# A change to a kernel

A Trainium2 kernel in raw Bass. Each change is traced through the code before it is run; then its result is given, and at the end why.

## The inputs

From the reference program:

~~~python
D_MODEL = 1024
BATCH = 1
SEQ = 256
DEPTH = 1
EPS = 1e-6
ROPE_THETA = 10000.0
Q_BLOCK = 128
A_HEADS = 8
A_HEAD_DIM = 64
A_WIDTH = A_HEADS * A_HEAD_DIM
MOBA_BLOCK = 256
MOBA_TOPK = 3
B_HEADS = 8
B_NOPE = 64
B_ROPE = 32
B_QK = B_NOPE + B_ROPE
B_V = 64
B_Q_RANK = 384
B_KV_RANK = 256
B_WIDTH = B_HEADS * B_V
D_FF = 4 * D_MODEL
IN_SPLITS = (A_WIDTH, A_WIDTH, A_WIDTH, B_Q_RANK, B_KV_RANK, B_ROPE, D_MODEL, D_MODEL)
IN_WIDTH = sum(IN_SPLITS)
kernel_name = "hybrid_gated_moba_mla_block"
_drawn_inputs = setup_inputs
def setup_inputs(seed: int = 0) -> dict:
    key = jax.random.key(seed)
    ks = jax.random.split(key, 15)
    def dense(k, fan_in, shape):
        return jax.random.normal(k, shape, jnp.float32) * fan_in ** -0.5
    def gain(k, shape):
        return 1.0 + 0.02 * jax.random.normal(k, shape, jnp.float32)
    return {
        "x": jax.random.normal(ks[0], (BATCH, SEQ, D_MODEL), jnp.float32),
        "g_mix": gain(ks[1], (DEPTH, D_MODEL)),
        "w_in": dense(ks[2], D_MODEL, (DEPTH, D_MODEL, IN_WIDTH)),
        "b_gate": 0.02 * jax.random.normal(ks[3], (DEPTH, 2, D_MODEL), jnp.float32),
        "g_cq": gain(ks[4], (DEPTH, B_Q_RANK)),
        "w_q_up": dense(ks[5], B_Q_RANK, (DEPTH, B_Q_RANK, B_HEADS * B_QK)),
        "g_ckv": gain(ks[6], (DEPTH, B_KV_RANK)),
        "w_kv_up": dense(ks[7], B_KV_RANK, (DEPTH, B_KV_RANK, B_HEADS * (B_NOPE + B_V))),
        "w_o_a": dense(ks[8], A_WIDTH, (DEPTH, A_WIDTH, D_MODEL)),
        "w_o_b": dense(ks[9], B_WIDTH, (DEPTH, B_WIDTH, D_MODEL)),
        "w_out": dense(ks[10], D_MODEL, (DEPTH, D_MODEL, D_MODEL)),
        "g_mlp": gain(ks[11], (DEPTH, D_MODEL)),
        "w_ff1": dense(ks[12], D_MODEL, (DEPTH, D_MODEL, D_FF)),
        "w_ff2": dense(ks[13], D_FF, (DEPTH, D_FF, D_MODEL)),
        "g_final": gain(ks[14], (D_MODEL,)),
    }
def setup_inputs(seed=0):
    import zlib
    import numpy as np
    out = dict(_drawn_inputs(seed))
    spreads = {}
    factors = {'g_mix': 8.0, 'b_gate': 8.0, 'g_cq': 8.0, 'g_ckv': 8.0, 'g_mlp': 9.054, 'g_final': 8.278}
    for name, (base, spread) in spreads.items():
        noise = np.random.default_rng([zlib.crc32(name.encode()), seed]).standard_normal(out[name].shape)
        drawn = base * np.exp(spread * noise) if base else spread * noise
        out[name] = jnp.asarray(drawn.astype(out[name].dtype))
    for name, factor in factors.items():
        out[name] = (out[name] * factor).astype(out[name].dtype)
    return out
~~~

## The kernel

This version passes the check below. Parts that the changes do not touch are left out, as marked.

~~~python
from contextlib import ExitStack
import numpy as np
import concourse.bass as bass
from concourse import mybir
F32 = mybir.dt.float32
F32R = mybir.dt.float32r
BF16 = mybir.dt.bfloat16
ALU = mybir.AluOpType
ACT = mybir.ActivationFunctionType
AX_X = mybir.AxisListType.X
P = 128
SEQ, D = 256, 1024
TT = SEQ // P
KT = D // P
A_HEADS, A_DIM = 8, 64
# ... lines 16 to 21 stand in the diff
ROPE_THETA = 10000.0
SCALE_A = float(A_DIM) ** -0.5
SCALE_B = float(B_QK) ** -0.5
MASKED = -3.0e38
ROOT_D = float(D) ** 0.5
QUART = 256
HALF = 512
COL_QA, COL_KA, COL_VA = 0, A_WIDTH, 2 * A_WIDTH
COL_CQ = 3 * A_WIDTH
COL_CKV = COL_CQ + Q_RANK
CKV_W = KV_RANK + B_ROPE
COL_GATE = COL_CKV + CKV_W
CQ, CKV, KA, QA, VA, QB0, QB1, KVB0, KVB1, GATE0 = range(10)
NGATE = 2 * D // HALF
CHUNKS = GATE0 + NGATE
SHAPE = {CQ: (Q_RANK, KT), CKV: (CKV_W, KT), KA: (HALF, KT), QA: (HALF, KT), VA: (HALF, KT),
         QB0: (4 * B_QK, 3), QB1: (4 * B_QK, 3), KVB0: (HALF, 2), KVB1: (HALF, 2)}
SHAPE.update({GATE0 + n: (HALF, KT) for n in range(NGATE)})
SLOTS = 4
SLOT_W = 2048
UNITS_OF = {}
_u = 0
for _c in range(CHUNKS):
    _n = 2 if SHAPE[_c][1] == KT else 1
# ... lines 46 to 48 left out
U_WO = _u
# ... lines 50 to 54 left out
GROUPS = [(path, t, range(h, h + (4 >> t))) for path in range(2) for t in range(TT)
# ... lines 56 to 61 left out
S_BANK = 4
S_HALF = HALF // 2
O_GROUP = [max(g for g in range(NG) if GROUPS[g][:2] == (path, t)) for path in range(2) for t in range(TT)]
T_BANK = (6, 4)
O_BANK = 7
QK_BANK = (7, 4, 5, 6)
# ... lines 68 to 82 left out
def rope_tables(dim):
    half = dim // 2
# ... lines 85 to 87 left out
    c = np.concatenate([cos, cos], axis=1).reshape(TT, P, dim).transpose(1, 0, 2)
    s = np.concatenate([-sin, sin], axis=1).reshape(TT, P, dim).transpose(1, 0, 2)
    return np.ascontiguousarray(np.stack([c, s], axis=1))
def hybrid_block(nc, x, g_mix, w_in, b_gate, g_cq, w_q_up, g_ckv, w_kv_up, w_o_a, w_o_b, w_out,
# ... lines 92 to 100 left out
    with ExitStack() as ctx:
        def sb(name, shape, dt):
            return ctx.enter_context(nc.sbuf_tensor(name, shape, dt))
        def sem(name):
            return ctx.enter_context(nc.semaphore(name))
# ... lines 106 to 113 left out
        qkT_b = sb("qkT_b", [P, 2, 8, SEQ], F32)
        rows = sb("rows", [P, 4, HALF], F32)
        prob = sb("prob", [P, 4, HALF], F32)
        k_rope = sb("k_rope", [P, TT, B_ROPE], F32)
        k_tmp = sb("k_tmp", [P, 2, B_ROPE], F32)
        tab_a = sb("tab_a", [P, 2, TT, A_DIM], F32)
        tab_b = sb("tab_b", [P, 2, TT, B_ROPE], F32)
# ... lines 121 to 134 left out
        with ExitStack() as mixer:
# ... lines 136 to 138 left out
            qkT_a = mixer.enter_context(nc.sbuf_tensor("qkT_a", [P, 2, 4, SEQ], F32))
# ... lines 140 to 143 left out
        ps = ctx.enter_context(nc.psum_tensor("ps", [P, 8, HALF], F32))
# ... lines 145 to 149 left out
        g_mlp_row = qkT_b[:, 1, 0:4, :].rearrange("p a b -> p (a b)")
        g_fin_row = qkT_b[:, 1, 4:8, :].rearrange("p a b -> p (a b)")
        oT_hi = lat_hi[:, :, :].rearrange("p (path k) s -> p path k s", path=2)
        oT_lo = lat_lo[:, :, :].rearrange("p (path k) s -> p path k s", path=2)
# ... lines 154 to 157 left out
        left_raw = [rows[:, 2 * p:2 * p + 2, :].rearrange("p a b -> p (a b)") for p in range(2)]
        p1_copy, v_sum, q_sum = t3_raw[:, 0, :], t3_raw[:, 1, :], t24_raw[:, 0, :]
        final_rows = qkT_b[:, 0, :, :].rearrange("p (t a) b -> p t (a b)", t=TT)
# ... lines 161 to 168 left out
        grow_landed = sem("grow_landed")
        first_landed = [sem(f"first_landed{u}") for u in range(2)]
        raw_landed = [sem(f"raw_landed{s}") for s in range(SLOTS)]
        out_stored = sem("out_stored")
        zeroed = sem("zeroed")
        const_ready = sem("const_ready")
        whi_ready = sem("whi_ready")
        wlo_ready = sem("wlo_ready")
        chunk_half = sem("chunk_half")
        w2_used = sem("w2_used")
        x_turned = sem("x_turned")
        xT_hi_done = sem("xT_hi_done")
        xT_lo_done = sem("xT_lo_done")
        chunk_done = sem("chunk_done")
        act_read = sem("act_read")
        ssq_done = sem("ssq_done")
        var_done = sem("var_done")
        rstd_done = sem("rstd_done")
        lat_rows = sem("lat_rows")
        latT = sem("latT")
        latT_hi = sem("latT_hi")
        latT_lo = sem("latT_lo")
        rope_part = sem("rope_part")
# ... lines 192 to 197 stand in the diff
        max_ready = sem("max_ready")
        p_ready = sem("p_ready")
        p_turned = sem("p_turned")
        pT_ready = sem("pT_ready")
        pv_done = sem("pv_done")
        rrow_ready = sem("rrow_ready")
        p_scaled = sem("p_scaled")
        oT_hi_done = sem("oT_hi_done")
        oT_lo_done = sem("oT_lo_done")
        gate_lin = sem("gate_lin")
        gate_done = sem("gate_done")
        y_done = sem("y_done")
        m_part = sem("m_part")
        m_rows = sem("m_rows")
        m_turned = sem("m_turned")
        mT_hi = sem("mT_hi")
        mT_lo = sem("mT_lo")
        mix_done = sem("mix_done")
        res_done = sem("res_done")
        h_rows = sem("h_rows")
        h_turned = sem("h_turned")
        hT_hi = sem("hT_hi")
        hT_lo = sem("hT_lo")
# ... lines 221 to 247 left out
        fin_scaled = sem("fin_scaled")
        fin_gain = sem("fin_gain")
        fin_sum = sem("fin_sum")
        fin_ssq = sem("fin_ssq")
        fin_eps = sem("fin_eps")
        fin_rstd = sem("fin_rstd")
        gfin_ready = sem("gfin_ready")
        fin_rows = sem("fin_rows")
        fin_rows_act = sem("fin_rows_act")
        out_stored_act = sem("out_stored_act")
        ACT_READ = {CQ: (lat_rows, 2), CKV: (lat_rows, 4), VA: (act_read, 2), QB0: (rows_act, 2),
                    QB1: (rows_act, 4), KVB0: (rows_act, 6), KVB1: (rows_act, 8)}
        DVE_READ = {CKV: (krope_done, 2), KA: (rows_dve, 2), QA: (rows_dve, 4), QB0: (rows_dve, 6),
                    QB1: (rows_dve, 8)}
        DVE_READ.update({GATE0 + q: (gate_lin, TT * (q + 1)) for q in range(NGATE)})
        def used(u):
            for c in range(CHUNKS):
                first, n, _ = UNITS_OF[c]
                if first <= u < first + n:
                    if u < first + n - 1:
                        return chunk_half, 1 + sum(UNITS_OF[b][1] == 2 for b in range(c))
                    return chunk_done, TT * (c + 1)
            if u < U_OUT:
                return y_done, 4 + u - U_WO + 1
# ... lines 272 to 277 stand in the diff
            for c in range(CHUNKS):
                first, n, kts = UNITS_OF[c]
                if first <= u < first + n:
                    k0, w = (u - first) * kts, SHAPE[c][0]
                    if c in (QB0, QB1):
                        return w_q_v[:, :, (c - QB0) * w:(c - QB0 + 1) * w]
                    if c in (KVB0, KVB1):
                        return w_kv_v[:, :, (c - KVB0) * w:(c - KVB0 + 1) * w]
                    col = {CQ: COL_CQ, CKV: COL_CKV, KA: COL_KA, QA: COL_QA, VA: COL_VA}.get(
                        c, COL_GATE + (c - GATE0) * HALF)
                    return w_in_v[:, k0:k0 + kts, col:col + w]
            if u < U_OUT:
                n, path = divmod(u - U_WO, 2)
                return w_o_v[path][:, :, n * HALF:(n + 1) * HALF]
            n, k = divmod(u - U_OUT, 2)
            return w_out_v[:, 4 * k:4 * k + 4, n * HALF:(n + 1) * HALF]
        def unit_width(u):
            if u >= U_FF:
                return SLOT_W
            s = unit_source(u).shape
            return s[1] * s[2]
        block = ctx.enter_context(nc.Block())
        @block.sync
        def _(sp):
            def load_unit(u):
                s, src = u % SLOTS, unit_source(u)
                dst = raw[:, s, 0:unit_width(u)].rearrange("p (k n) -> p k n", k=src.shape[1])
                if u >= SLOTS:
                    sp.wait_ge(wlo_ready, 2 * (u - SLOTS) + 2)
                sp.dma_start(dst, src).then_inc(raw_landed[s], 16)
            def load_first(u, h):
                src = unit_source(u)
                dst = raw[:, u, 0:unit_width(u)].rearrange("p (k n) -> p k n", k=src.shape[1])
                k = slice(2 * h, 2 * h + 2)
                sp.dma_start(dst[:, k, :], src[:, k, :]).then_inc((first_landed[u], raw_landed[u])[h], 16)
# ... lines 313 to 371 left out
        def _(pool):
# ... lines 373 to 389 left out
            def inverse_root(src, dst, w, width, rest=EPS):
                pool.tensor_scalar(var[:, dst:dst + w], src, 1.0 / width, rest, ALU.mult,
# ... lines 392 to 394 left out
                pool.tensor_tensor(rstd[:, dst:dst + w], var[:, dst:dst + w], neg_half[:, 0:w],
# ... lines 396 to 398 left out
            def scaled(src, dst, factor):
                pool.tensor_scalar(rstd[:, dst:dst + TT], rstd[:, src:src + TT], factor, None,
# ... lines 401 to 451 left out
        def _(act):
            def copy(dst, src, scale=1.0):
                return nc.scalar.activation(dst, src, ACT.Copy, scale=scale)
            def high(u, h):
                s, w = u % SLOTS, unit_width(u) // 2
                if u < 2:
                    act.wait_ge((first_landed[u], raw_landed[u])[h], 16)
                elif h == 0:
                    act.wait_ge(raw_landed[s], 16 * (u // SLOTS + 1))
                    if u >= SLOTS:
                        act.wait_ge(*used(u - SLOTS))
                copy(whi[:, s, h * w:(h + 1) * w], raw[:, s, h * w:(h + 1) * w]).then_inc(whi_ready, 1)
            def high_unit(u):
                high(u, 0)
                high(u, 1)
            def squares(src, n, col, junk):
                nc.scalar.activation(junk, src, ACT.Square, accum_out=ssq[:, col:col + 1]).then_inc(ssq_done, 1)
            def chunk(c, t):
                act.wait_ge(chunk_done, TT * c + t + 1)
                return ps[:, 2 * (c % 2) + t, 0:SHAPE[c][0]]
            def qkT_copy(e):
                act.wait_ge(qk_turned, e + 1)
                bank = QK_BANK[e % 4]
                src = ps[:, bank, :].rearrange("p (b s) -> p b s", b=4)
                if e < 4:
                    which, t = 1 - e // 2, e % 2
# ... lines 478 to 489 stand in the diff
                    r = rstd[:, N_CKV + t:N_CKV + t + 1]
                    h = 4 * (c - KVB0)
                    copy(v_b[:, t, h * B_V:(h + 4) * B_V].rearrange("p (h n) -> p h n", h=4),
                         src[:, :, B_NOPE:B_NOPE + B_V], r)
                else:
# ... lines 495 to 501 stand in the diff
            act.dma_start(grow[:, :], g_mix[0].rearrange("(k p) -> k p", p=P)).then_inc(gmix_landed, 16)
            act.wait_ge(zeroed, 4)
            nc.scalar.activation(rrow[:, 0, 0:TT], neg_half[:, :], ACT.Exp)
            high(0, 0)
            act.wait_ge(gains_turned, 1)
            copy(gcol[:, 0:KT], ps[:, G_BANK, 0:KT]).then_inc(gcol_ready, 1)
            act.wait_ge(gcol_ready, 1)
            def x_high(k0, k1):
                for k in range(k0, k1):
                    if k % 2 == 0:
                        act.wait_ge(x_turned, k // 2 + 1)
                    copy(xT_hi[:, k, :], ps[:, 4 + k // 2, (k % 2) * SEQ:(k % 2 + 1) * SEQ],
                         gcol[:, k:k + 1]).then_inc(xT_hi_done, 1)
            x_high(0, 4)
            high(0, 1)
            high(1, 0)
            x_high(4, 8)
            high(1, 1)
            for i in range(len(X_PARTS)):
                act.wait_ge(x_landed[i], 16)
            for t in range(TT):
                squares(xs[:, t, :], D, N_MIX + t, rows[:, 2 * t:2 * t + 2, :].rearrange("p a b -> p (a b)"))
                high_unit(2 + t)
            high_unit(4)
            act.wait_ge(rstd_done, RSTD_MIX)
            for t in range(TT):
                copy(cq_rows[:, t, :], chunk(CQ, t), rstd[:, N_MIX + t:N_MIX + t + 1]).then_inc(lat_rows, 1)
            act.wait_ge(lat_rows, 2)
            for t in range(TT):
                squares(cq_rows[:, t, :], Q_RANK, N_CQ + t, prob[:, 2 + t, 0:Q_RANK])
            high_unit(5)
            high_unit(6)
            for t in range(TT):
                copy(ckv_rows[:, t, :], chunk(CKV, t)[:, 0:KV_RANK],
                     rstd[:, N_MIX + t:N_MIX + t + 1]).then_inc(lat_rows, 1)
            act.wait_ge(lat_rows, 4)
            for t in range(TT):
                squares(ckv_rows[:, t, :], KV_RANK, N_CKV + t, prob[:, 2 + t, 0:KV_RANK])
            high_unit(7)
            act.wait_ge(gains_turned, 2)
            copy(gcol[:, KT:KT + 5], ps[:, GLAT_BANK, 0:5]).then_inc(gcol_ready, 1)
            act.wait_ge(gcol_ready, 2)
            for k in range(5):
                if k % 2 == 0:
                    act.wait_ge(latT, k // 2 + 1)
                copy(lat_hi[:, k, :], ps[:, 4 + k // 2, (k % 2) * SEQ:(k % 2 + 1) * SEQ],
# ... lines 548 to 557 left out
            for t in range(TT):
                copy(v_a[:, t, :], chunk(VA, t), rstd[:, N_MIX + t:N_MIX + t + 1]).then_inc(act_read, 1)
# ... lines 560 to 566 left out
            up_both(KVB0)
# ... lines 568 to 570 left out
            def exps(g):
                path, t, heads = GROUPS[g]
                keys = P * (t + 1)
# ... lines 574 to 576 left out
                for i, h in enumerate(heads):
                    col = g % 2 * S_HALF + i // 2 * keys
                    e = nc.scalar.activation(prob[:, g % 2, i * keys:(i + 1) * keys],
                                             ps[:, S_BANK + i % 2, col:col + keys], ACT.Exp,
                                             bias=negmax[:, g, i:i + 1],
                                             accum_out=rowsum[:, 2 * path + t, h:h + 1])
# ... lines 583 to 589 left out
            def oT_high(j):
                path, t = divmod(j, 2)
                act.wait_ge(pv_done, O_GROUP[j] + 1)
                copy(oT_hi[:, path, :, t * P:(t + 1) * P],
                     ps[:, O_BANK, :].rearrange("p (b s) -> p b s", b=4)).then_inc(oT_hi_done, 1)
            def pT_copy(g):
# ... lines 596 to 598 left out
                copy(prob[:, 2 + g % 2, :], ps[:, T_BANK[g % 2], :]).then_inc(pT_ready, 1)
            up_both(KVB1)
# ... lines 601 to 621 left out
            def turned_high(j, done, ready, t, half, scale=1.0):
                act.wait_ge(done, j + 1)
                copy(xT_hi[:, 4 * half:4 * half + 4, t * P:(t + 1) * P],
# ... lines 625 to 634 left out
            def res_squares(i, done, col):
                act.wait_ge(done, i + 1)
                t, n = divmod(i, 2)
                squares(xs[:, t, n * HALF:(n + 1) * HALF], HALF, col + i, prob[:, i, :])
# ... lines 639 to 651 left out
            def relu(c, p):
                act.wait_ge(u_done, c * 2 + p + 1)
                nc.scalar.activation(prob[:, p, :], ps[:, 4 + p, :], ACT.Relu).then_inc(u_act, 1)
# ... lines 655 to 658 left out
            def high_w1(c, p):
                s, w = ff_landed(c, p), SLOT_W // 2
                act.wait_ge(u_done, c * 2 + p - 1)
                for h in range(2):
                    copy(whi[:, s, h * w:(h + 1) * w], raw[:, s, h * w:(h + 1) * w]).then_inc(w1_hi, 1)
            def high_blocks(c, p):
                s, w = ff_landed(c, 2 + p), SLOT_W // 2
                act.wait_ge(w2_used, c * 2 + p - 1)
                copy(whi[:, s, w:], raw[:, s, w:]).then_inc(w2_hi, 1)
                act.wait_ge(t1_summed[p], c * 16)
                copy(whi[:, s, 0:w], raw[:, s, 0:w]).then_inc(w2_hi, 1)
            def high_t24(c, p):
                act.wait_ge(t24_ready, c * 2 + p - 1)
                copy(t24_hi[p], t24_raw[:, :, :].rearrange("p a b -> p (a b)")).then_inc(w2_hi, 1)
            def high_t3(c, p):
                act.wait_ge(t3_summed[p], c * 16)
                copy(t3_hi[p], t3_raw[:, p, :]).then_inc(w2_hi, 1)
            def high_last(p):
                s, w = ff_landed(FAST, 2 + p), SLOT_W // 2
                act.wait_ge(w2_used, FAST * 2 + p - 1)
                for h in range(2):
                    copy(whi[:, s, h * w:(h + 1) * w], raw[:, s, h * w:(h + 1) * w]).then_inc(last_hi, 1)
            def relu_square(c, p):
                act.wait_ge(u_done, c * 2 + p + 1)
                nc.scalar.activation(prob[:, p, :], ps[:, U_BANK, :], ACT.Relu).then_inc(u_act, 1)
                act.wait_ge(u_act, c * 2 + p + 1)
                nc.scalar.activation(rows[:, 2 * p + 1, :], prob[:, p, :], ACT.Square).then_inc(u_sq, 1)
            def lefts_high(c, p):
                act.wait_ge(w2_used, c * 2 + p - 1)
                act.wait_ge(s_part, c * 6 + 3 * p - 3)
                copy(left_hi_of[p][:, 0:LEFTS], left_raw[p][:, 0:LEFTS]).then_inc(left_hi, 1)
            def u_high(p):
                act.wait_ge(u_sq, FAST * 2 + p + 1)
                act.wait_ge(w2_used, FAST * 2 + p - 1)
                copy(left_hi_of[p][:, HALF:], left_raw[p][:, HALF:]).then_inc(uT_hi_done, 1)
# ... lines 694 to 717 left out
            copy(lat_hi[:, 0:4, 0:P], ps[:, 6, :].rearrange("p (b s) -> p b s", b=4)).then_inc(uT_hi_done, 1)
# ... lines 719 to 723 left out
            copy(lat_hi[:, 0:4, P:2 * P], ps[:, 7, :].rearrange("p (b s) -> p b s", b=4)).then_inc(uT_hi_done, 1)
# ... lines 725 to 735 left out
            copy(p1_copy, ps[:, P1, :]).then_inc(p1_read, 1)
# ... lines 737 to 739 left out
            def final_act(t, n):
# ... lines 741 to 746 left out
                copy(final_rows[:, t, cols], final_rows[:, t, cols],
                     rstd[:, N_FIN + t:N_FIN + t + 1]).then_inc(fin_rows_act, 1)
            res_squares(0, fin_res, SSQ_FIN)
            res_squares(1, fin_res, SSQ_FIN)
            final_act(0, 0)
            res_squares(2, fin_res, SSQ_FIN)
            act.wait_ge(ssq_done, 13)
            nc.scalar.activation(var[:, 10:11], ssq[:, SSQ_FIN + 2:SSQ_FIN + 3], ACT.Copy,
                                 bias=D * EPS).then_inc(fin_eps, 1)
            act.wait_ge(fin_res, 4)
            squares(xs[:, 1, HALF:HALF + QUART], QUART, SSQ_FIN + 3, prob[:, 3, 0:QUART])
            final_act(0, 1)
            final_act(1, 0)
            act.wait_ge(fin_rows_act, 3)
            act.dma_start(out_v[:, 1, 0:HALF], final_rows[:, 1, 0:HALF]).then_inc(out_stored_act, 16)
        @block.vector
        def _(dve):
            def low(u, h):
                s, w = u % SLOTS, unit_width(u) // 2
                dve.wait_ge(whi_ready, 2 * u + h + 1)
                nc.vector.tensor_tensor(wlo[:, s, h * w:(h + 1) * w], raw[:, s, h * w:(h + 1) * w],
                                        whi[:, s, h * w:(h + 1) * w].bitcast(F32),
                                        ALU.subtract).then_inc(wlo_ready, 1)
            def low_unit(u):
                low(u, 0)
                low(u, 1)
            def chunk(c, t):
# ... lines 774 to 780 stand in the diff
                shape = dict(h=heads)
                a = tmp_a.rearrange("p (h n) -> p h n", **shape)
                b = tmp_b.rearrange("p (h n) -> p h n", **shape)
                cos, sin = bcast(tab[:, 0, t, :], heads), bcast(tab[:, 1, t, :], heads)
                nc.vector.scalar_tensor_tensor(out=a, in0=src, scalar=r, in1=cos, op0=ALU.mult, op1=ALU.mult)
                nc.vector.scalar_tensor_tensor(out=b[:, :, 0:half], in0=src[:, :, half:dim], scalar=r,
                                               in1=sin[:, :, 0:half], op0=ALU.mult, op1=ALU.mult)
                nc.vector.scalar_tensor_tensor(out=b[:, :, half:dim], in0=src[:, :, 0:half], scalar=r,
                                               in1=sin[:, :, half:dim], op0=ALU.mult,
# ... lines 790 to 795 stand in the diff
                    src = chunk(c, t).rearrange("p (h n) -> p h n", h=A_HEADS)
                    col = (N_MIX if c == KA else R_QA) + t
                    slot = 2 * (c - KA) + t
                    rotate(src, rows[:, slot, :].rearrange("p (h n) -> p h n", h=A_HEADS), tab_a, t,
                           rstd[:, col:col + 1], A_HEADS, A_DIM, prob[:, 0, :],
                           prob[:, 1, :], rows_dve, slot)
            def rotate_qb(c):
                for t in range(TT):
# ... lines 804 to 818 stand in the diff
            def x_low(k0, k1):
                for k in range(k0, k1):
                    dve.wait_ge(xT_hi_done, k // 2 * 2 + 2)
                    nc.vector.scalar_tensor_tensor(out=xT_lo[:, k, :],
                                                   in0=ps[:, 4 + k // 2, (k % 2) * SEQ:(k % 2 + 1) * SEQ],
                                                   scalar=gcol[:, k:k + 1], in1=xT_hi[:, k, :].bitcast(F32),
                                                   op0=ALU.mult, op1=ALU.subtract).then_inc(xT_lo_done, 1)
            x_low(0, 4)
            low(0, 1)
            low(1, 0)
            x_low(4, 8)
            low(1, 1)
            for u in range(2, 7):
                low_unit(u)
            dve.wait_ge(tab_landed, 32)
            dve.wait_ge(rstd_done, RSTD_MIX)
            for t in range(TT):
                dve.wait_ge(lat_rows, 3 + t)
                rotate(chunk(CKV, t)[:, KV_RANK:CKV_W].rearrange("p (h n) -> p h n", h=1),
                       k_rope[:, t:t + 1, :], tab_b, t, rstd[:, N_MIX + t:N_MIX + t + 1], 1, B_ROPE,
                       k_tmp[:, 0, :], k_tmp[:, 1, :], krope_done, t)
            low_unit(7)
            dve.wait_ge(gcol_ready, 2)
            for k in range(5):
                dve.wait_ge(latT_hi, min(k // 2 * 2 + 2, 5))
                nc.vector.scalar_tensor_tensor(out=lat_lo[:, k, :],
                                               in0=ps[:, 4 + k // 2, (k % 2) * SEQ:(k % 2 + 1) * SEQ],
                                               scalar=gcol[:, KT + k:KT + k + 1],
                                               in1=lat_hi[:, k, :].bitcast(F32),
                                               op0=ALU.mult, op1=ALU.subtract).then_inc(latT_lo, 1)
            low_unit(8)
            rotate_a(KA)
            low_unit(9)
            low_unit(10)
            dve.wait_ge(rstd_done, RSTD_QA)
            rotate_a(QA)
            low_unit(11)
            low_unit(12)
            low_unit(13)
            dve.wait_ge(rstd_done, RSTD_QB)
            rotate_qb(QB0)
            low_unit(14)
# ... lines 861 to 867 stand in the diff
                n = len(heads)
                top = negmax[:, 2 * pair:2 * pair + 2, 0:n]
                dve.wait_ge(scored, pair + 1)
                nc.vector.tensor_reduce(top.rearrange("p g (j b) -> p b (g j)", b=2) if n == 4 else
                                        top.rearrange("p g b -> p b g"),
                                        ps[:, S_BANK:S_BANK + 2, :].rearrange("p b (j k) -> p b j k", j=n),
                                        AX_X, ALU.max, negate=True).then_inc(max_ready, 1)
            def p_scale(g):
                path, t, heads = GROUPS[g]
                keys, n = P * (t + 1), len(heads)
                r = rrow[:, 2 * path + t, heads[0]:heads[0] + n]
                dve.wait_ge(p_ready, g + 1)
                nc.vector.reciprocal(r, rowsum[:, 2 * path + t, heads[0]:heads[0] + n]).then_inc(rrow_ready, 1)
                dve.wait_ge(rrow_ready, g + 1)
                p = prob[:, g % 2, :].rearrange("p (h k) -> p h k", h=n)
                nc.vector.tensor_tensor(p, p, r.unsqueeze(2).broadcast_to([P, n, keys]),
                                        ALU.mult).then_inc(p_scaled, 1)
            def oT_low(j):
                path, t = divmod(j, 2)
                dve.wait_ge(oT_hi_done, j + 1)
                nc.vector.tensor_tensor(oT_lo[:, path, :, t * P:(t + 1) * P],
                                        ps[:, O_BANK, :].rearrange("p (b s) -> p b s", b=4),
                                        oT_hi[:, path, :, t * P:(t + 1) * P].bitcast(F32),
                                        ALU.subtract).then_inc(oT_lo_done, 1)
            def gate_rows(q):
                for t in range(TT):
                    g = gates[:, t, q * HALF:(q + 1) * HALF]
# ... lines 895 to 901 stand in the diff
                if 2 * pair - 1 in O_GROUP:
                    oT_low(O_GROUP.index(2 * pair - 1))
                p_scale(2 * pair)
                p_scale(2 * pair + 1)
                low_unit(U_GATE + AHEAD + 1 + pair)
                if pair % 2 == 1:
                    if pair == 1:
                        dve.wait_ge(bias_landed, 32)
                    gate_rows(pair // 2)
            oT_low(3)
            low_unit(U_GATE + AHEAD + 1 + PAIRS)
            gate_rows(NGATE - 1)
            def gated(i):
                t, n = divmod(i, 2)
                if i:
                    dve.wait_ge(m_rows, i)
                for path in range(2):
                    q = 2 * path + n
                    dve.wait_ge(gate_done, TT * q + t + 1)
                    dve.wait_ge(y_done, 2 * i + path + 1)
                    m = nc.vector.scalar_tensor_tensor(out=prob[:, path, :],
                                                       in0=gates[:, t, q * HALF:(q + 1) * HALF],
                                                       scalar=1.0, in1=ps[:, Y_BANK[i] + path, :],
                                                       op0=ALU.add, op1=ALU.mult)
                m.then_inc(m_part, 1)
                dve.wait_ge(m_part, i + 1)
                nc.vector.tensor_tensor(rows[:, i, :], prob[:, 0, :], prob[:, 1, :], ALU.add)\
# ... lines 929 to 949 left out
            def residual(i, done, ready):
                t, n = divmod(i, 2)
                dve.wait_ge(done, i + 1)
                xr = xs[:, t, n * HALF:(n + 1) * HALF]
                nc.vector.tensor_tensor(xr, ps[:, ROW_BANK[i], :], xr, ALU.add).then_inc(ready, 1)
            def h_norm(t):
# ... lines 956 to 959 left out
                nc.vector.scalar_tensor_tensor(out=rows[:, 2 * t:2 * t + 2, :].rearrange("p a b -> p (a b)"),
# ... lines 961 to 1023 left out
            def left_sums(c, p):
# ... lines 1025 to 1027 left out
                nc.vector.tensor_tensor(r[:, S3:S1 + 1, :], r[:, A11:A22 + 1:2, :], bcast(r[:, A21, :], 2),
# ... lines 1029 to 1074 left out
            def square(c, p):
                dve.wait_ge(u_act, c * 2 + p + 1)
                nc.vector.scalar_tensor_tensor(out=prob[:, 2 + p, :], in0=ps[:, 4 + p, :], scalar=0.0,
                                               in1=prob[:, p, :], op0=ALU.max, op1=ALU.mult)\
# ... lines 1079 to 1149 left out
            nc.vector.scalar_tensor_tensor(out=prob[:, 0, 0:QUART], in0=tail, scalar=1.0, in1=tail,
# ... lines 1151 to 1161 left out
        def _(pe):
            def product(dst, a_hi, a_lo, b_hi, b_lo, start, stop):
                nc.tensor.matmul(dst, a_hi, b_hi, start=start, stop=False)
                nc.tensor.matmul(dst, a_hi, b_lo, start=False, stop=False)
                return nc.tensor.matmul(dst, a_lo, b_hi, start=False, stop=stop)
            def turn(bank, srcs, width, done):
                for b, src in enumerate(srcs):
                    m = nc.tensor.transpose(ps[0:width, bank, b * P:(b + 1) * P], src, ident[:, :])
                m.then_inc(done, 1)
            def blocks(ap, w=P):
                return [ap[:, b * w:(b + 1) * w] for b in range(4)]
            def proj(c, k):
                first, n, kts = UNITS_OF[c]
                w, kn = SHAPE[c]
                u = first + k // kts
                if k % kts == 0:
                    pe.wait_ge(wlo_ready, 2 * u + (1 if kts % 2 == 0 else 2))
                elif kts % 2 == 0 and k % kts == kts // 2:
                    pe.wait_ge(wlo_ready, 2 * u + 2)
                if k == 0 and c - 2 in ACT_READ:
                    pe.wait_ge(*ACT_READ[c - 2])
                if k == 0 and c - 2 in DVE_READ:
                    pe.wait_ge(*DVE_READ[c - 2])
                up = QB0 <= c <= KVB1
                a_hi, a_lo, k0 = (lat_hi, lat_lo, 0 if c < KVB0 else 3) if up else (xT_hi, xT_lo, 0)
                for t in range(TT):
                    m = product(ps[:, 2 * (c % 2) + t, 0:w],
                                a_hi[:, k0 + k, t * P:(t + 1) * P], a_lo[:, k0 + k, t * P:(t + 1) * P],
                                whi[:, u % SLOTS, k % kts * w:(k % kts + 1) * w],
                                wlo[:, u % SLOTS, k % kts * w:(k % kts + 1) * w],
                                k == 0, k == kn - 1)
                    if k == kn - 1:
                        m.then_inc(chunk_done, 1)
                if k % kts == kts - 1 and k < kn - 1:
                    m.then_inc(chunk_half, 1)
            def proj_all(c, start=0, end=None):
                for k in range(start, SHAPE[c][1] if end is None else end):
# ... lines 1199 to 1209 stand in the diff
                pe.wait_ge(lat_rows, 4)
                tiles = [cq_rows[:, :, k * P:(k + 1) * P] for k in range(3)] + \
                        [ckv_rows[:, :, k * P:(k + 1) * P] for k in range(2)]
                turn(4, [tiles[k][:, t, :] for k in (0, 1) for t in range(TT)], P, latT)
                turn(5, [tiles[k][:, t, :] for k in (2, 3) for t in range(TT)], P, latT)
                turn(6, [tiles[k][:, t, :] for k in (4,) for t in range(TT)], P, latT)
            pe.wait_ge(warm_ready, 1)
            for _ in range(WARM_UP):
                nc.tensor.matmul(ps[:, 0, 0:P], warm[:, :], warm[:, :], start=True, stop=True)
            def turn_x(b):
                turn(4 + b, [xs[:, t, k * P:(k + 1) * P] for k in (2 * b, 2 * b + 1) for t in range(TT)],
                     P, x_turned)
            pe.wait_ge(const_ready, 3)
            pe.wait_ge(gmix_landed, 16)
            nc.tensor.transpose(ps[:, G_BANK, 0:KT], grow[:, :], ident[0:KT, 0:KT]).then_inc(gains_turned, 1)
            for b in range(2):
                pe.wait_ge(x_landed[b], 16)
                turn_x(b)
            for _ in range(REWARM):
                nc.tensor.matmul(ps[:, 0, 0:P], warm[:, :], warm[:, :], start=True, stop=True)
            for k in range(KT):
                if k == 3:
                    pe.wait_ge(x_landed[2], 16)
# ... lines 1233 to 1252 left out
            proj_all(QB0)
            proj_all(QB1)
            turn_qk(4)
            turn_qk(5)
            proj_all(KVB0)
            turn_qk(6)
            turn_qk(7)
            proj_all(KVB1)
            def masks(pair):
                t = GROUPS[2 * pair][1]
                keys = P * (t + 1)
                if pair == 0:
                    pe.wait_ge(qkT_ready, 11)
                else:
                    pe.wait_ge(pT_ready, 2 * pair)
                n = HALF // keys
                for b in range(2):
                    dst = ps[:, S_BANK + b, :].rearrange("p (j k) -> p j k", j=n)[:, :, t * P:keys]
                    nc.tensor.matmul(dst, ident_h[:, :], bcast(causal[:, :], n), start=True, stop=False,
                                     skip_group_check=True)
            def scores(pair):
                path, t, _ = GROUPS[2 * pair]
                keys = P * (t + 1)
# ... lines 1276 to 1290 stand in the diff
                if g == 0:
                    pe.wait_ge(qkT_ready, 12)
                elif g % 2 == 0:
                    pe.wait_ge(pT_ready, g - 1)
                turn(T_BANK[g % 2], blocks(prob[:, g % 2, :]), P, p_turned)
            def values(g):
                path, t, heads = GROUPS[g]
                pe.wait_ge(pT_ready, g + 1)
                if g == 0:
                    pe.wait_ge(act_read, 2)
                if g == NG // 2:
                    pe.wait_ge(rows_act, 8)
                if g - 1 in O_GROUP:
                    pe.wait_ge(oT_lo_done, O_GROUP.index(g - 1) + 1)
                v = (v_a, v_b)[path]
                for i in range(0, len(heads), 2):
                    for kb in range(t + 1):
                        for j in (i, i + 1):
                            h, b = heads[j], j * (t + 1) + kb
                            m = nc.tensor.matmul(ps[h % 2 * 64:h % 2 * 64 + 64, O_BANK, h // 2 * P:(h // 2 + 1) * P],
                                                 v[:, kb, h * 64:(h + 1) * 64],
                                                 prob[:, 2 + g % 2, b * P:(b + 1) * P],
                                                 start=(kb == 0), stop=(kb == t))
                m.then_inc(pv_done, 1)
            for slot in range(NGATE * KT):
                if slot in (1, 2):
                    turn_qk(6 + 2 * slot)
                    turn_qk(7 + 2 * slot)
                if slot in SCORE_SLOT:
                    masks(SCORE_SLOT.index(slot))
                if slot in VALUE_SLOT:
                    g = 2 * VALUE_SLOT.index(slot)
                    values(g)
                    values(g + 1)
                if slot in SCORE_SLOT:
                    scores(SCORE_SLOT.index(slot))
                if slot in TURN_SLOT:
                    g = 2 * TURN_SLOT.index(slot)
                    turn_p(g)
                    turn_p(g + 1)
                proj(GATE0 + slot // KT, slot % KT)
            def mixer_out(i):
                t, n = divmod(i, 2)
                for path in range(2):
                    u = U_WO + 2 * n + path
                    if t == 0:
                        pe.wait_ge(wlo_ready, 2 * u + 2)
                    if path == 0:
# ... lines 1339 to 1345 left out
                    for k in range(4):
                        m = product(ps[:, Y_BANK[i] + path, :], oT_hi[:, path, k, t * P:(t + 1) * P],
                                    oT_lo[:, path, k, t * P:(t + 1) * P],
# ... lines 1349 to 1351 left out
            def turn_m(i):
# ... lines 1353 to 1355 left out
                turn(4 + i, blocks(rows[:, i, :]), P, m_turned)
# ... lines 1357 to 1383 left out
            def turn_h(t):
                pe.wait_ge(h_rows, t + 1)
                for half in range(2):
                    turn(4 + 2 * t + half, blocks(rows[:, 2 * t + half, :]), P, h_turned)
            turn_h(0)
            out_proj(3, 0, KT)
            def mlp_in(p):
                s = (U_FF + p) % SLOTS
                four = ps[:, U_BANK, :].rearrange("p (b s) -> p b s", b=4)
                for f, dst in enumerate((four[:, 0:4:3, :], four[:, 1:3, :])):
                    for k in range(KT):
                        w = slice(k * 256 + f * P, k * 256 + (f + 1) * P)
                        h_hi, h_lo = (h[:, k, :].rearrange("p (t s) -> p t s", t=TT) for h in (xT_hi, xT_lo))
                        m = product(dst, whi[:, s, w], wlo[:, s, w], h_hi, h_lo, k == 0, k == KT - 1)
# ... lines 1398 to 1455 left out
            def turn_u(t):
                pe.wait_ge(u_sq, t + 1)
                turn(6 + t, blocks(prob[:, 2 + t, :]), P, u_turned)
# ... lines 1459 to 1513 left out
def kernel(**inputs):
# ... lines 1515 to 1519 left out
    given += [("rope_a", rope_tables(A_DIM)), ("rope_b", rope_tables(B_ROPE))]
# ... lines 1521 to 1524 left out
    for i, (shape, dtype) in enumerate(_OUTS):
# ... lines 1526 to 1530 left out
~~~

## The check

Each version is built for the chip and then run in the instruction-level simulator with its race detector on. The run must end, and the outputs must be finite and agree with the reference within bounds. A version can fail by a data race, a semaphore race, a deadlock, NaN or inf, wrong values, a read of memory that it has not written, or a refusal by the build. The simulator fills memory that was never written with NaN and refuses most reads of bytes that still belong to an earlier tile.

## Change 1, to the kernel above

~~~diff
--- before.py
+++ after.py
@@ -16,6 +16,9 @@
 A_WIDTH = A_HEADS * A_DIM
 B_HEADS, B_NOPE, B_ROPE, B_V = 8, 64, 32, 64
 B_QK = B_NOPE + B_ROPE
+NOPE_4, ROPE_4 = 4 * B_NOPE, 4 * B_ROPE
+TURNED = 4
+ROPE_BLOCK = 2
 Q_RANK, KV_RANK = 384, 256
 D_FF = 4 * D
 EPS = 1e-6
@@ -192,6 +195,7 @@
         rows_dve = sem("rows_dve")
         rows_act = sem("rows_act")
         krope_done = sem("krope_done")
+        rope_zero = sem("rope_zero")
         qk_turned = sem("qk_turned")
         qkT_ready = sem("qkT_ready")
         scored = sem("scored")
@@ -272,6 +276,8 @@
             if u < U_FF:
                 return mix_done, 3 + (u - U_OUT) // 2
             return (u_done, 2) if u < U_FF + 2 else (w2_used, u - U_FF - 1)
+        def turned_blocks(e):
+            return {8: 4, 9: 4, 10: 2, 11: 2}.get(e, 3)
         def bcast(ap, n):
             return ap.unsqueeze(1).broadcast_to([P, n, ap.shape[-1]])
         def unit_source(u):
@@ -478,12 +484,13 @@
                     copy(qkT_a[:, which, :, t * P:(t + 1) * P], src).then_inc(qkT_ready, 1)
                 else:
                     which, c, t = (e - 4) // 4, (e - 4) % 4 // 2, e % 2
-                    copy(qkT_b[0:B_QK, which, 4 * c:4 * c + 4, t * P:(t + 1) * P],
-                         src[0:B_QK, :, :]).then_inc(qkT_ready, 1)
+                    n = turned_blocks(e)
+                    copy(qkT_b[:, which, TURNED * c:TURNED * c + n, t * P:(t + 1) * P],
+                         src[:, 0:n, :]).then_inc(qkT_ready, 1)
             def up_rows(c, t):
                 src = chunk(c, t).rearrange("p (h n) -> p h n", h=4)
                 slot = 2 * ((c - QB0) % 2) + t
-                dst = rows[:, slot, 0:4 * B_QK].rearrange("p (h n) -> p h n", h=4)
+                dst = rows[:, slot, 0:NOPE_4].rearrange("p (h n) -> p h n", h=4)
                 if c >= KVB0:
                     act.wait_ge(qk_turned, 4 + 2 * (c - KVB0) + t + 1)
                     act.wait_ge(rstd_done, RSTD_CKV)
@@ -495,7 +502,7 @@
                     act.wait_ge(qk_turned, 2 * (c - QB0) + t + 1)
                     act.wait_ge(rstd_done, RSTD_QB)
                     r = rstd[:, R_QB + t:R_QB + t + 1]
-                copy(dst[:, :, 0:B_NOPE], src[:, :, 0:B_NOPE], r).then_inc(rows_act, 1)
+                copy(dst, src[:, :, 0:B_NOPE], r).then_inc(rows_act, 1)
             def up_both(c):
                 up_rows(c, 0)
                 up_rows(c, 1)
@@ -774,7 +781,7 @@
                 dve.wait_ge(chunk_done, TT * c + t + 1)
                 return ps[:, 2 * (c % 2) + t, 0:SHAPE[c][0]]
             n_rot = [0]
-            def rotate(src, dst, tab, t, r, heads, dim, tmp_a, tmp_b, done, before):
+            def rotate(src, dst, tab, t, r, heads, dim, tmp_a, tmp_b, done, before, parity=False):
                 if before:
                     dve.wait_ge(done, before)
                 half = dim // 2
@@ -790,6 +797,8 @@
                                                op1=ALU.mult).then_inc(rope_part, 1)
                 n_rot[0] += 1
                 dve.wait_ge(rope_part, n_rot[0])
+                if parity:
+                    a, b = (x.rearrange("p (e o) n -> p e o n", o=2) for x in (a, b))
                 nc.vector.tensor_tensor(dst, a, b, ALU.add).then_inc(done, 1)
             def rotate_a(c):
                 for t in range(TT):
@@ -804,15 +813,19 @@
                     src = chunk(c, t).rearrange("p (h n) -> p h n", h=4)[:, :, B_NOPE:B_QK]
                     slot = 2 * (c - QB0) + t
                     dve.wait_ge(rows_act, slot + 1)
-                    dst = rows[:, slot, 0:4 * B_QK].rearrange("p (h n) -> p h n", h=4)[:, :, B_NOPE:B_QK]
+                    dst = rows[:, slot, NOPE_4:NOPE_4 + ROPE_4].rearrange("p (o e n) -> p e o n", o=2, e=2)
                     rotate(src, dst, tab_b, t, rstd[:, R_QB + t:R_QB + t + 1], 4, B_ROPE,
-                           prob[:, 0, 0:4 * B_ROPE], prob[:, 1, 0:4 * B_ROPE], rows_dve, 4 + slot)
-            def spread_kb(c):
+                           prob[:, 0, 0:ROPE_4], prob[:, 1, 0:ROPE_4], rows_dve, 4 + slot, parity=True)
+            def spread_kb():
                 for t in range(TT):
-                    slot = 2 * (c - KVB0) + t
-                    dve.wait_ge(qk_turned, 4 + slot + 1)
-                    dst = rows[:, slot, 0:4 * B_QK].rearrange("p (h n) -> p h n", h=4)[:, :, B_NOPE:B_QK]
-                    nc.vector.tensor_copy(dst, bcast(k_rope[:, t, :], 4)).then_inc(rows_dve, 1)
+                    dve.wait_ge(qk_turned, 4 + t + 1)
+                    rope = rows[:, t, NOPE_4:NOPE_4 + 2 * ROPE_4]
+                    nc.vector.memset(rope, 0.0).then_inc(rope_zero, 1)
+                    dve.wait_ge(rope_zero, t + 1)
+                    for e in range(2):
+                        dst = rope[:, e * ROPE_4:(e + 1) * ROPE_4].rearrange("p (o e n) -> p o e n", o=2, e=2)
+                        m = nc.vector.tensor_copy(dst[:, :, e, :], bcast(k_rope[:, t, :], 2))
+                    m.then_inc(rows_dve, 1)
             nc.vector.memset(warm[:, :], 0.0).then_inc(warm_ready, 1)
             low(0, 0)
             dve.wait_ge(gcol_ready, 1)
@@ -861,7 +874,7 @@
             rotate_qb(QB1)
             low_unit(15)
             dve.wait_ge(krope_done, 2)
-            spread_kb(KVB0)
+            spread_kb()
             low_unit(16)
             def row_max(pair):
                 heads = GROUPS[2 * pair][2]
@@ -895,7 +908,6 @@
                     nc.vector.scalar_tensor_tensor(out=g, in0=chunk(GATE0 + q, t),
                                                    scalar=rstd[:, N_MIX + t:N_MIX + t + 1], in1=g,
                                                    op0=ALU.mult, op1=ALU.add).then_inc(gate_lin, 1)
-            spread_kb(KVB1)
             low_unit(U_GATE + AHEAD)
             for pair in range(PAIRS):
                 row_max(pair)
@@ -1199,11 +1211,12 @@
                     proj(c, k)
             def turn_qk(e):
                 slot = e % 4
-                pe.wait_ge(rows_dve, e + 1)
+                if e < 10:
+                    pe.wait_ge(rows_dve, e + 1)
                 if e >= 4:
                     pe.wait_ge(rows_act, e - 4 + 1)
                     pe.wait_ge(qkT_ready, e - 3)
-                    turn(QK_BANK[e % 4], blocks(rows[:, slot, 0:4 * B_QK], B_QK), B_QK, qk_turned)
+                    turn(QK_BANK[e % 4], blocks(rows[:, slot, :])[0:turned_blocks(e)], P, qk_turned)
                 else:
                     turn(QK_BANK[e % 4], blocks(rows[:, slot, :]), P, qk_turned)
             def turn_latents():
@@ -1276,15 +1289,25 @@
                 heads = [h for g in (2 * pair, 2 * pair + 1) for h in GROUPS[g][2]]
                 if pair == NG // 4:
                     pe.wait_ge(qkT_ready, 12)
-                for i, h in enumerate(heads):
+                def score(h, q, k, stop):
+                    i = h - heads[0]
                     dst = ps[:, S_BANK + i % 2, i // 2 * keys:(i // 2 + 1) * keys]
-                    if path == 0:
-                        b = h % 2 * A_DIM
-                        q, k = (qkT_a[b:b + A_DIM, w, h // 2, :] for w in range(2))
-                    else:
-                        q, k = (qkT_b[0:B_QK, w, h, :] for w in range(2))
-                    m = nc.tensor.matmul(dst, q[:, t * P:(t + 1) * P], k[:, 0:keys], start=False, stop=True,
-                                         skip_group_check=True)
+                    return nc.tensor.matmul(dst, q[:, t * P:(t + 1) * P], k[:, 0:keys], start=False, stop=stop,
+                                            skip_group_check=True)
+                for two in range(heads[0], heads[-1], 2):
+                    for h in (two, two + 1):
+                        b = h % 2 * B_NOPE
+                        if path == 0:
+                            q, k = (qkT_a[b:b + A_DIM, w, h // 2, :] for w in range(2))
+                        else:
+                            q, k = (qkT_b[b:b + B_NOPE, w, TURNED * (h // 4) + h % 4 // 2, :] for w in range(2))
+                        m = score(h, q, k, path == 0)
+                    if path:
+                        for h in (two, two + 1):
+                            b = h % 2 * 2 * B_ROPE
+                            q = qkT_b[b:b + 2 * B_ROPE, 0, TURNED * (h // 4) + ROPE_BLOCK, :]
+                            k = qkT_b[b:b + 2 * B_ROPE, 1, ROPE_BLOCK + h % 4 // 2, :]
+                            m = score(h, q, k, True)
                 m.then_inc(scored, 1)
             def turn_p(g):
                 pe.wait_ge(p_scaled, g + 1)
~~~

### Trace

1. Hunks in order.
- Constants: `NOPE_4`=256, `ROPE_4`=128, `TURNED`=4, `ROPE_BLOCK`=2.
- New semaphore `rope_zero`.
- Helper `turned_blocks(e)`: 3 for e=4..7, 4 for 8 and 9, 2 for 10 and 11.
- `qkT_copy`: all 128 partitions, n blocks, from `QK_BANK` into `qkT_b`.
- `up_rows`: nope packed in `rows[:, slot, 0:256]`.
- `rotate`: `parity` view of the final add.
- `rotate_qb`: destination is `rows[:, slot, 256:384]`.
- `spread_kb`: KVB0 slots only, memset of 256:512, then two copies.
- `spread_kb(KVB1)` removed, with its two `qk_turned` waits and two `rows_dve` increments.
- `turn_qk`: `rows_dve` wait only for e<10, width P, fewer blocks.
- `scores`: path 1 becomes two 64-row products per head in banks 4 and 5.

2. Query rope layout. `rearrange("p (o e n) -> p e o n", o=2, e=2)` puts element [e,o,n] at o*64+e*32+n. The source view `"p (e o) n -> p e o n"` with o=2 takes head 2e+o. Head 0 lands at 0, head 1 at 64, head 2 at 32, head 3 at 96. Both sides have shape [128,2,2,32]. The destination needs three free dimensions with steps 32, 64 and 1; the source is contiguous. Is that legal for `tensor_tensor`? The Trainium skill's page on DVE scalar operands names a three-pattern layout of 3-D patterns, and its SBUF page says the channel count is carried apart from the step pairs, so three free dimensions fit. The generator builds its tuple from the old `a, b` before they are rebound.

3. Key rope layout. For e=0 the target is `rope[:, 0:128]` viewed as p o e n, slice `[:, :, 0, :]`: columns 0..31 and 64..95. For e=1 the target is `rope[:, 128:256]`, slice e=1: columns 32..63 and 96..127. `bcast(k_rope[:, t, :], 2)` has shape [128,2,32], as the slice does. The rest is zero from the memset. After turning, block 2 holds key rope at partitions 0..31 and 64..95; block 3 holds it at 32..63 and 96..127.

4. Products by hand. Head 0: b=0, query block 2 partitions 0..63 holds q0 then q2; key block 2 partitions 0..63 holds rope then zeros, giving q0·rope. Head 3: b=64, partitions 64..127 hold q1 then q3; key block 3 holds zeros then rope, giving q3·rope. Head 6: h//4=1, query block 4+2=6, b=0, holds q4 then q6; key block 2+1=3, zeros then rope, giving q6. Head 7 is the same in the upper half. The key rope is shared by all heads, so blocks 2 and 3 of group 0 serve heads 4..7 too. Nope: head 5 has b=64, block 4+0, and `up_rows` packs heads 4,5 into the first 128 columns. These all agree with the old 96-deep product.

5. Are all `qkT_b` bytes read also written? e=4,5 (QB0) write [0] blocks 0..2; e=6,7 write [0] blocks 4..6. e=8,9 write [1] blocks 0..3; e=10,11 write [1] blocks 4,5. Scores read [0] 0,1,2,4,5,6 and [1] 0..5. Each is covered at both t. No score read touches the missing blocks.

6. Are all `rows` bytes turned also fresh? e=4..7 turn columns 0..383: 0..255 from ACT, 256..383 from DVE. e=8,9 turn 0..511: ACT nope, DVE memset and copies. e=10,11 turn 0..255, ACT only. Waits: e=8 needs `rows_dve`>=9 and `rows_act`>=5; the DVE counts are KA 2, QA 4, QB0 6, QB1 8, then spread t=0 gives 9 and t=1 gives 10. e=10 and e=11 need `rows_act` 7 and 8, which `up_rows(KVB1, t)` posts. Skipping `rows_dve` there matches the removed increments; demanding 11 would have hung, and `if e < 10` prevents it. No printed line waits for a higher value; left-out lines cannot be checked.

7. Overwrites in `rows`. `spread_kb` t=0 waits `qk_turned`>=5, which e=4 (slot 0) posts; t=1 waits 6, posted by e=5 (slot 1). `up_rows(KVB0, t)` waits 4+t+1 as well, KVB1 waits 7 and 8. ACT and DVE write disjoint columns. `rotate_qb` writes slot s after `rows_act`>=s+1, and ACT had waited for `qk_turned` s+1 first.

8. Same-engine dependency in `spread_kb`: the memset increments `rope_zero`, and `dve.wait_ge(rope_zero, t + 1)` precedes the copies. Values 1 and 2 have one producer. Only the second copy signals `rows_dve`. Does this cover the first? The skill's TensorE page calls DVE's queue strict FIFO, which leaves the disjoint first copy finished earlier; `rotate` leans on the same shape with `rope_part`, though there within one engine. A small doubt remains about how the detector credits it across engines.

9. What did the removed DVE waits on `qk_turned` 7 and 8 order? Next on DVE are `low_unit`, guarded by `whi_ready`, and `row_max(0)`, guarded by `scored`. Scores come after all the turns on PE. Nothing printed relied on the removed waits.

10. PSUM turn banks. Width is now 128 partitions, and n blocks are written and exactly n copied by `src[:, 0:n, :]`. Bank reuse is held by `qkT_ready` e-3. `masks(0)` waits 11, covering e=9 in bank 4 and e=10 in bank 5. Path 1 scores wait 12, so e=11's copy is complete.

11. Accumulation. The mask matmul with `start=True` clears the bank's bits on all quadrants and sets those of columns t*P..keys. A nope product then adds there and overwrites elsewhere, setting bits; the rope product adds everywhere. For t=1, head 0: columns 0..127 overwritten, 128..255 added onto the mask, then rope added on both. No later start occurs in the bank within the pair. Sums near -3e38 stay finite.

12. Row tiles. Even heads use partitions 0..63 and bank 4, odd heads 64..127 and bank 5, for both nope and rope, since i%2 equals h%2 with `heads[0]` even. The skill's PSUM page warns of different row tiles writing one bank at once; each bank here sees a single half tile after the full-height mask. The order nope even, nope odd, rope even, rope odd preserves this.

13. Loop ends. t=0: heads 0..7, `range(0, 7, 2)` yields 0,2,4,6; i//2*128 reaches 384..511. t=1: heads 4..7, `range(4, 7, 2)` yields 4,6; i//2*256 reaches 256..511. Each head is written once per part, and `m` is the last matmul, so `scored` follows every one.

14. Aliases: `qkT_b` partitions 96..127 are newly used, while the gain and final views span all partitions and their load waits had to follow the last scores already. The wait lines are left out.

15. Weighing: layout, counts and bank order all close. The riskiest new access is PE's full-width turn of `rows` slots 0 and 1 at e=8,9, closed by `pe.wait_ge(rows_dve, e + 1)` with `m.then_inc(rows_dve, 1)`. The forecast is that the version passes.

Verdict before the run: it passes the check (chance of passing: 90 in 100).

### Result

The version passed the check. It also gave the right result on a Trainium2 chip.

## Why change 1 passed

A near version failed with a data race:

~~~text
PsumBankConflict: PSUM bank conflict (core 0): PE WRITE(ps) and the earlier PE WRITE(ps) both use PSUM bank 4, partitions 0-31, and nothing orders them: the earlier instruction is PE instruction #575 and engine PE is only synchronized with PE instructions through #556. PSUM collision: two Tensor Engine matmuls from different row tiles (stationary operands at SBUF partitions 0 and 32, tiling mode 32x128) write the same PSUM bank quadrant (partitions 0-127 and 0-127) without ordering. The PE array runs different row tiles of one tiling mode concurrently; on trn2 this is NRT error 1004 (PSUM_COLLISION) at 4 or more fp32 columns per matmul and silently wrong sums at 1-2 columns.
[cut]
~~~

From that version to this one (the hunks that bear on the fault; one other is left out):

~~~diff
--- before.py
+++ after.py
@@ -18,4 +18,6 @@
 B_QK = B_NOPE + B_ROPE
 NOPE_4, ROPE_4 = 4 * B_NOPE, 4 * B_ROPE
+TURNED = 4
+ROPE_BLOCK = 2
 Q_RANK, KV_RANK = 384, 256
 D_FF = 4 * D
@@ -275,5 +278,5 @@
             return (u_done, 2) if u < U_FF + 2 else (w2_used, u - U_FF - 1)
         def turned_blocks(e):
-            return 2 if e >= 10 else 3
+            return {8: 4, 9: 4, 10: 2, 11: 2}.get(e, 3)
         def bcast(ap, n):
             return ap.unsqueeze(1).broadcast_to([P, n, ap.shape[-1]])
@@ -483,5 +486,5 @@
                     which, c, t = (e - 4) // 4, (e - 4) % 4 // 2, e % 2
                     n = turned_blocks(e)
-                    copy(qkT_b[:, which, 3 * c:3 * c + n, t * P:(t + 1) * P],
+                    copy(qkT_b[:, which, TURNED * c:TURNED * c + n, t * P:(t + 1) * P],
                          src[:, 0:n, :]).then_inc(qkT_ready, 1)
             def up_rows(c, t):
@@ -817,6 +820,11 @@
                 for t in range(TT):
                     dve.wait_ge(qk_turned, 4 + t + 1)
-                    dst = rows[:, t, NOPE_4:NOPE_4 + ROPE_4].rearrange("p (h n) -> p h n", h=4)
-                    nc.vector.tensor_copy(dst, bcast(k_rope[:, t, :], 4)).then_inc(rows_dve, 1)
+                    rope = rows[:, t, NOPE_4:NOPE_4 + 2 * ROPE_4]
+                    nc.vector.memset(rope, 0.0).then_inc(rope_zero, 1)
+                    dve.wait_ge(rope_zero, t + 1)
+                    for e in range(2):
+                        dst = rope[:, e * ROPE_4:(e + 1) * ROPE_4].rearrange("p (o e n) -> p o e n", o=2, e=2)
+                        m = nc.vector.tensor_copy(dst[:, :, e, :], bcast(k_rope[:, t, :], 2))
+                    m.then_inc(rows_dve, 1)
             nc.vector.memset(warm[:, :], 0.0).then_inc(warm_ready, 1)
             low(0, 0)
@@ -1293,10 +1301,12 @@
                             q, k = (qkT_a[b:b + A_DIM, w, h // 2, :] for w in range(2))
                         else:
-                            q, k = (qkT_b[b:b + B_NOPE, w, 3 * (h // 4) + h % 4 // 2, :] for w in range(2))
+                            q, k = (qkT_b[b:b + B_NOPE, w, TURNED * (h // 4) + h % 4 // 2, :] for w in range(2))
                         m = score(h, q, k, path == 0)
                     if path:
                         for h in (two, two + 1):
-                            b = B_ROPE * (2 * (h % 2) + h % 4 // 2)
-                            m = score(h, qkT_b[b:b + B_ROPE, 0, 3 * (h // 4) + 2, :], qkT_b[b:b + B_ROPE, 1, 2, :], True)
+                            b = h % 2 * 2 * B_ROPE
+                            q = qkT_b[b:b + 2 * B_ROPE, 0, TURNED * (h // 4) + ROPE_BLOCK, :]
+                            k = qkT_b[b:b + 2 * B_ROPE, 1, ROPE_BLOCK + h % 4 // 2, :]
+                            m = score(h, q, k, True)
                 m.then_inc(scored, 1)
             def turn_p(g):
~~~

The easiest place to break is the rope product. It shares a bank with the same head's nope product and with the other heads of its parity.

The message and the PSUM page give the rule: two matmuls from different row tiles of one tiling mode must not write one bank quadrant unordered. A bank here follows `i % 2`, which equals `h % 2`.

The near version took `b = B_ROPE * (2 * (h % 2) + h % 4 // 2)` with 32 rows. Heads 0 and 2 then start at partitions 0 and 32, and both write bank 4. The message names exactly those partitions, mode 32x128 and bank 4; the pair is likely two such rope products.

This version takes `b = h % 2 * 2 * B_ROPE` with 64 rows. Every even head starts at 0 and writes bank 4; every odd head starts at 64 and writes bank 5. The nope products use the same halves, so each bank meets one 64-row tile.

A 64-row slice also carries the rope rows of a second head. `nc.vector.memset(rope, 0.0)` and the two copies cancel them: key block 2 has rope then zeros in each half, block 3 zeros then rope. `ROPE_BLOCK + h % 4 // 2` picks the block.

The trace in hindsight. The forecast was right. Step 12 decided it: it pairs 64-row halves with banks 4 and 5, the rule the near version broke. Steps 3 and 4 close its price, the zeros that cancel the second head's rows. Step 15 nevertheless ranks the turn of `rows` as the riskiest access, where the near run points to the row tiles of step 12.

Recounting gives `rows_dve` 9 and 10 after the spread, and 11 is demanded by no printed line.

Step 8 rested partly on a guess, that the first copy is covered by the second's increment; the race detector accepted it, and the chip run was right. Step 14 rested on left-out wait lines, and the pass settles them for the simulator.

To carry over. When a contraction is split into shorter matmuls that share a PSUM bank, list start partition, row count, output partitions and bank for every head, and check that no bank quadrant receives two different row tiles of one tiling mode unordered. If rows are widened to achieve this, check that the extra rows meet written zeros in the other operand.
